# Layer-B Q/K/V projection: the RMS factor applied at PSUM evacuation, and the start-up order and PSUM tags of the forget-gate and first Q/K gemms

A Trainium2 kernel in Tile, reviewed for correctness before it was run.

## The reference

~~~python
import jax, jax.numpy as jnp
from jax import lax
import numpy as np
D_MODEL = 1024
BATCH = 1
SEQ = 1024
DEPTH = 2
N_META = 16
HEAD_DIM = 64
A_Q_HEADS = D_MODEL // HEAD_DIM
A_KV_HEADS = A_Q_HEADS // 4
IDX_HEADS = 8
IDX_DIM = 64
B_HEADS = D_MODEL // HEAD_DIM
D_FF = 4 * D_MODEL
BLOCK = 128
TOPK_MAX = 256
ROPE_THETA = 10000.0
EPS = 1e-6
N_A = DEPTH // 2
N_B = DEPTH - N_A
A_Q_W = A_Q_HEADS * HEAD_DIM
A_KV_W = A_KV_HEADS * HEAD_DIM
IDX_Q_W = IDX_HEADS * IDX_DIM
A_SPLITS = (A_Q_W, A_Q_W + A_KV_W, A_Q_W + 2 * A_KV_W,
            A_Q_W + 2 * A_KV_W + IDX_Q_W, A_Q_W + 2 * A_KV_W + IDX_Q_W + IDX_DIM)
A_IN_W = A_SPLITS[-1] + IDX_HEADS
B_W = B_HEADS * HEAD_DIM
KV_IN_W = 2 * B_W + B_HEADS
kernel_name = "yoco_dsa_fox_hybrid"
def rms_norm(x, g):
    xf = x.astype(jnp.float32)
    y = xf * lax.rsqrt(jnp.mean(xf * xf, axis=-1, keepdims=True) + EPS)
    return (y * g.astype(jnp.float32)).astype(x.dtype)
def rope_tables(T, dim):
    inv = 1.0 / (ROPE_THETA ** (jnp.arange(0, dim, 2, dtype=jnp.float32) / dim))
    ang = jnp.arange(T, dtype=jnp.float32)[:, None] * inv[None, :]
    return jnp.cos(ang), jnp.sin(ang)
def rope(x, cos, sin):
    x1, x2 = jnp.split(x, 2, axis=-1)
    c = cos[None, :, None, :]
    s = sin[None, :, None, :]
    return jnp.concatenate([x1 * c - x2 * s, x1 * s + x2 * c], axis=-1).astype(x.dtype)
def sq_relu_mlp(x, w1, w2):
    h = jax.nn.relu(x @ w1)
    return (h * h) @ w2
def dsa_attention(h, w_in, q_gain, k_gain, w_out, cos, sin, topk):
    B, T, _ = h.shape
    R = A_Q_HEADS // A_KV_HEADS
    nblk = T // BLOCK
    q, k, v, qi, ki, wi = jnp.split(h @ w_in, list(A_SPLITS), axis=-1)
    q = rope(rms_norm(q.reshape(B, T, A_Q_HEADS, HEAD_DIM), q_gain), cos, sin)
    k = rope(rms_norm(k.reshape(B, T, A_KV_HEADS, HEAD_DIM), k_gain), cos, sin)
    v = v.reshape(B, T, A_KV_HEADS, HEAD_DIM)
    qi = rope(qi.reshape(B, T, IDX_HEADS, IDX_DIM), cos, sin)
    ki = rope(ki[:, :, None, :], cos, sin)[:, :, 0, :]
    wi = wi.astype(jnp.float32) * (IDX_HEADS ** -0.5 * IDX_DIM ** -0.5)
    qb = q.reshape(B, nblk, BLOCK, A_KV_HEADS, R, HEAD_DIM)
    qib = qi.reshape(B, nblk, BLOCK, IDX_HEADS, IDX_DIM)
    wib = wi.reshape(B, nblk, BLOCK, IDX_HEADS)
    key_pos = jnp.arange(T)
    scale = HEAD_DIM ** -0.5
    def per_seq(args):
        qb_s, qib_s, wib_s, k_s, v_s, ki_s = args
        def per_block(bargs):
            blk, q_blk, qi_blk, w_blk = bargs
            qpos = blk * BLOCK + jnp.arange(BLOCK)
            causal = key_pos[None, :] <= qpos[:, None]
            logits = jnp.einsum('qhd,sd->qhs', qi_blk, ki_s,
                                preferred_element_type=jnp.float32)
            score = jnp.einsum('qh,qhs->qs', w_blk, jax.nn.relu(logits))
            score = jnp.where(causal, score, -jnp.inf)
            _, idx = lax.top_k(score, topk)
            valid = idx <= qpos[:, None]
            k_sel = k_s[idx]
            v_sel = v_s[idx]
            s = jnp.einsum('qgrd,qkgd->qgrk', q_blk, k_sel,
                           preferred_element_type=jnp.float32) * scale
            s = jnp.where(valid[:, None, None, :], s, -jnp.inf)
            p = jax.nn.softmax(s, axis=-1).astype(v_s.dtype)
            return jnp.einsum('qgrk,qkgd->qgrd', p, v_sel)
        return lax.map(per_block, (jnp.arange(nblk), qb_s, qib_s, wib_s))
    o = lax.map(per_seq, (qb, qib, wib, k, v, ki))
    return o.reshape(B, T, A_Q_W) @ w_out
def shared_kv(h, w_kv, f_bias, k_gain):
    B, T, _ = h.shape
    k, v, fl = jnp.split(h @ w_kv, [B_W, 2 * B_W], axis=-1)
    k = rms_norm(k.reshape(B, T, B_HEADS, HEAD_DIM), k_gain)
    v = v.reshape(B, T, B_HEADS, HEAD_DIM)
    log_f = jax.nn.log_sigmoid(fl.astype(jnp.float32) + f_bias.astype(jnp.float32))
    c = jnp.cumsum(log_f, axis=1).transpose(0, 2, 1)
    return k, v, c
def fox_attention(h, w_q, q_gain, w_out, k, v, c):
    B, T, _ = h.shape
    q = rms_norm((h @ w_q).reshape(B, T, B_HEADS, HEAD_DIM), q_gain)
    scale = HEAD_DIM ** -0.5
    outs = []
    for blk in range(T // BLOCK):
        q0, q1 = blk * BLOCK, (blk + 1) * BLOCK
        s = jnp.einsum('bqhd,bshd->bhqs', q[:, q0:q1], k[:, :q1],
                       preferred_element_type=jnp.float32) * scale
        decay = c[:, :, q0:q1, None] - c[:, :, None, :q1]
        causal = jnp.arange(q0, q1)[:, None] >= jnp.arange(q1)[None, :]
        s = jnp.where(causal, s + decay, -jnp.inf)
        p = jax.nn.softmax(s, axis=-1).astype(v.dtype)
        outs.append(jnp.einsum('bhqs,bshd->bqhd', p, v[:, :q1]))
    o = jnp.concatenate(outs, axis=1)
    return o.reshape(B, T, B_W) @ w_out
def setup_inputs(seed: int = 0) -> dict:
    key = jax.random.key(seed)
    ks = jax.random.split(key, 18)
    def dense(k, shape, fan_in, scale=1.0):
        return jax.random.normal(k, shape, jnp.float32) * (scale * fan_in ** -0.5)
    def gain(k, shape):
        return 1.0 + 0.02 * jax.random.normal(k, shape, jnp.float32)
    kv_kv = dense(ks[11], (D_MODEL, 2 * B_W), D_MODEL)
    kv_f = dense(ks[17], (D_MODEL, B_HEADS), D_MODEL, 0.25)
    return {
        "x": jax.random.normal(ks[0], (BATCH, SEQ, D_MODEL), jnp.float32),
        "meta_tokens": jax.random.normal(ks[1], (N_META, D_MODEL), jnp.float32),
        "attn_norm": gain(ks[2], (DEPTH, D_MODEL)),
        "mlp_norm": gain(ks[3], (DEPTH, D_MODEL)),
        "mlp_w1": dense(ks[4], (DEPTH, D_MODEL, D_FF), D_MODEL),
        "mlp_w2": dense(ks[5], (DEPTH, D_FF, D_MODEL), D_FF),
        "a_w_in": dense(ks[6], (N_A, D_MODEL, A_IN_W), D_MODEL),
        "a_q_gain": gain(ks[7], (N_A, HEAD_DIM)),
        "a_k_gain": gain(ks[8], (N_A, HEAD_DIM)),
        "a_w_out": dense(ks[9], (N_A, A_Q_W, D_MODEL), A_Q_W),
        "kv_norm": gain(ks[10], (D_MODEL,)),
        "kv_w": jnp.concatenate([kv_kv, kv_f], axis=1),
        "kv_f_bias": jax.random.uniform(ks[12], (B_HEADS,), jnp.float32, 1.0, 4.0),
        "kv_k_gain": gain(ks[13], (HEAD_DIM,)),
        "b_w_q": dense(ks[14], (N_B, D_MODEL, B_W), D_MODEL),
        "b_q_gain": gain(ks[15], (N_B, HEAD_DIM)),
        "b_w_out": dense(ks[16], (N_B, B_W, D_MODEL), B_W),
    }
def reference(x, meta_tokens, attn_norm, mlp_norm, mlp_w1, mlp_w2,
              a_w_in, a_q_gain, a_k_gain, a_w_out,
              kv_norm, kv_w, kv_f_bias, kv_k_gain,
              b_w_q, b_q_gain, b_w_out):
    B, S, D = x.shape
    T = S + N_META
    Tp = -(-T // BLOCK) * BLOCK
    meta = jnp.broadcast_to(meta_tokens.astype(x.dtype)[None], (B, N_META, D))
    h = jnp.concatenate([meta, x], axis=1)
    h = jnp.pad(h, ((0, 0), (0, Tp - T), (0, 0)))
    cos, sin = rope_tables(Tp, HEAD_DIM)
    topk = min(TOPK_MAX, S // 4)
    shared = None
    for i in range(DEPTH):
        hn = rms_norm(h, attn_norm[i])
        if i < N_A:
            h = h + dsa_attention(hn, a_w_in[i], a_q_gain[i], a_k_gain[i], a_w_out[i],
                                  cos, sin, topk)
        else:
            if i == N_A:
                shared = shared_kv(rms_norm(h, kv_norm), kv_w, kv_f_bias, kv_k_gain)
            j = i - N_A
            h = h + fox_attention(hn, b_w_q[j], b_q_gain[j], b_w_out[j],
                                  shared[0], shared[1], shared[2])
        h = h + sq_relu_mlp(rms_norm(h, mlp_norm[i]), mlp_w1[i], mlp_w2[i])
    return h[:, N_META:N_META + S]
_drawn_inputs = setup_inputs
def setup_inputs(seed=0):
    import zlib
    import numpy as np
    out = dict(_drawn_inputs(seed))
    spreads = {}
    factors = {'attn_norm': 3.578,
     'a_q_gain': 8.0,
     'a_k_gain': 8.0,
     'kv_norm': 8.0,
     'kv_k_gain': 8.0,
     'b_q_gain': 8.0}
    for name, (base, spread) in spreads.items():
        noise = np.random.default_rng([zlib.crc32(name.encode()), seed]).standard_normal(out[name].shape)
        drawn = base * np.exp(spread * noise) if base else spread * noise
        out[name] = __import__('jax').numpy.asarray(drawn.astype(out[name].dtype))
    for name, factor in factors.items():
        out[name] = (out[name] * factor).astype(out[name].dtype)
    return out
~~~

## The kernel before

This version deadlocked:

~~~text
DeadlockException: Deadlock detected!
Tile h2_22493 (needed by I-22494, InstDMACopy from kernel.py::1324) is waiting for a slot of tag 'A' of pool 'big' (bufs=1); all of that tag's slots are held by xhb_14790.
Tile bvs2_16841 (needed by I-16842, InstMemset from kernel.py::1146) is waiting for a slot of tag 'bvs' of pool 'bw' (bufs=2); all of that tag's slots are held by bvs0_15229, bvs1_15896.
Tile wh47_15198 (needed by I-15202, InstActivation from kernel.py::131) is waiting for a slot of tag 'wh' of pool 'wp' (bufs=2); all of that tag's slots are held by wh45_14893, wh46_14926.
Tile ps506_14932 (needed by I-14933, InstMatmult from kernel.py::181) is waiting for a slot of tag 'ps' of pool 'ps0' (bufs=4); all of that tag's slots are held by ps502_14825, ps503_14826, ps504_14827, ps505_14899.
Tile wr49_15590 (needed by I-15593, InstDMACopy from kernel.py::145) is waiting for a slot of tag 'wr' of pool 'wp' (bufs=2); all of that tag's slots are held by wr47_15197, wr48_15357.
If the tiles on a line above must be live at the same time, raise bufs= for their tag or give some of them another tag.
  line 1364, in kernel: with _tile.TileContext(nc) as tc:
~~~

Parts that the change does not touch are left out, as marked.

~~~python
import math
from contextlib import ExitStack
from itertools import islice
import concourse.bass as bass
import concourse.tile as tile
from concourse import mybir
from concourse.masks import make_identity
from concourse._compat import with_exitstack
F32 = mybir.dt.float32
F32R = mybir.dt.float32r
I32 = mybir.dt.int32
AF = mybir.ActivationFunctionType
OP = mybir.AluOpType
PSUM = bass.MemoryType.PSUM
P = 128
D = 1024
NK = D // P
SEQ = 1024
NMETA = 16
T = SEQ + NMETA
NB = SEQ // P
NW = NB + 1
HD = 64
AH = 16
AG = 4
IH = 8
FF = 4096
TOPK = 256
EPS = 1e-6
NEG = -1.0e30
FAR = -3.0e38
FMIN = -(2.0 - 2.0 ** -23) * 2.0 ** 127
QW, KW = 1024, 256
CH_A = ((0, 348), (348, 346), (694, 346))
CH_Q = ((NMETA, 342), (NMETA + 342, 342), (NMETA + 684, 340))
CH_B = ((NMETA, 512), (NMETA + 512, 512))
CH_V = ((0, NMETA + 256), (NMETA + 256, 256), (NMETA + 512, 256), (NMETA + 768, 256))
SQW = 348
HMAX = T // 2
LOOKB = 2
PACE = 1.0
JORD = (3, 2, 1, 0)
ROPE_POOL = tuple(f"q{i}" for i in range(8)) + ("k0", "k1")
WHOLE_B = 4
LAGB = (6, 3)
FILLS = (7, 8, 7, 8)
BPB = (1, 1, 1, 1, 1, 1, 2, 2)
L = [NMETA + P * (b + 1) for b in range(NB)]
SC_OFF = {}
# ... lines 50 to 53 left out
SC_W = _o
SPARE = NK * T - SC_W
WIN = [(0, NMETA)] + [(NMETA + P * b, P) for b in range(NB)]
VWIN = [(P * b, P) for b in range(NB)] + [(SEQ, NMETA)]
Q0 = P - 32
ACT_SET = (3, 4, 6)
LAG = 2
K0 = L[3]
KA = 512
# ... lines 63 to 83 left out
def trunk(ctx: ExitStack, tc: tile.TileContext, x, meta_tokens, attn_norm, mlp_norm, mlp_w1, mlp_w2,
# ... lines 85 to 89 left out
    cst = ctx.enter_context(tc.tile_pool(name="cst", bufs=1))
    psum = {}
    def open_banks(name, sizes=None):
        psum.pop("wide", None)
        psum["n"] = sizes or {"ps": 4, "pt": 3, "po": 1, "pw": 2}
        psum["p"] = tc.alloc_tile_pool(name=name, bufs=1, space=PSUM, reuse_waits="tile")
    open_banks("psa", {"ps": 2, "pw": 3})
    wp = ctx.enter_context(tc.tile_pool(name="wp", bufs=2))
    big = ctx.enter_context(tc.tile_pool(name="big", bufs=1))
    n_ps = [0]
    def wide():
        n_ps[0] += 1
        return psum["p"].tile([P, 1024], F32, tag="pw", name=f"ps{n_ps[0]}", bufs=psum["n"].get("pw", 2))
    def bank(tag="ps"):
# ... lines 104 to 110 left out
        return psum["p"].tile([P, 512], F32, tag=tag, name=f"ps{n_ps[0]}", bufs=psum["n"][tag])
    nc.scalar.preload_act_table_set("natural_log_exp_and_others")
    ident = cst.tile([P, P], F32, name="ident")
    make_identity(nc, ident)
    sel = cst.tile([P, P], F32, name="sel")
    nc.vector.memset(sel, 0.0)
    nc.vector.memset(sel[0:HD, 0:HD], -0.5 / HD)
    nc.vector.memset(sel[HD:P, HD:P], -0.5 / HD)
    sel2 = cst.tile([P, 2], F32, name="sel2")
# ... lines 120 to 122 left out
    ones = cst.tile([P, P], F32, name="ones")
    nc.vector.memset(ones, -0.5 / D)
    eps = cst.tile([P, 1], F32, name="eps")
    nc.vector.memset(eps, EPS)
    gains = cst.tile([P, 6], F32, name="gains")
    G_AQ, G_AK, G_BK, G_BQ = (gains[:, i:i + 1] for i in range(4))
    ng = cst.tile([P, 4, NK], F32, name="ng")
    def copy(dst, src, scale=1.0):
        nc.scalar.activation(dst, src, AF.Copy, scale=scale)
    def f32(ap):
        return ap.bitcast(F32)
    def split(hi, lo, src, pool=False):
        copy(hi, src)
        (nc.gpsimd if pool else nc.vector).tensor_tensor(lo, src, f32(hi), OP.subtract)
    n_w = [0]
    def w_tiles():
        n_w[0] += 1
        i = n_w[0]
        return (wp.tile([P, NK, P], F32, tag="wr", name=f"wr{i}"), wp.tile([P, NK, P], F32R, tag="wh", name=f"wh{i}"),
                wp.tile([P, NK, P], F32R, tag="wl", name=f"wl{i}"))
    def weights(w, c0, n, r0=0, gain=None, pool=False):
        raw, wh, wl = w_tiles()
        nc.sync.dma_start(raw[:, :, 0:n], w[r0:r0 + D, c0:c0 + n].rearrange("(k p) m -> p k m", p=P))
        if gain is not None:
            nc.gpsimd.tensor_tensor(raw[:, :, 0:n], raw[:, :, 0:n],
                                    gain.rearrange("p (k o) -> p k o", o=1).to_broadcast([P, NK, n]), OP.mult)
        split(wh[:, :, 0:n], wl[:, :, 0:n], raw[:, :, 0:n], pool)
        return wh, wl
    def wide_weights(w, c0, gain=None):
        out_ = []
        for half in range(2):
            raw, wh, wl = (t.rearrange("p k m -> p (k m)").rearrange("p (k m) -> p k m", k=NK // 2) for t in w_tiles())
            nc.sync.dma_start(raw, w[half * 512:half * 512 + 512, c0:c0 + 256].rearrange("(k p) m -> p k m", p=P))
            if gain is not None:
                g = gain[:, 4 * half:4 * half + 4]
                nc.gpsimd.tensor_tensor(raw, raw, g.rearrange("p (k o) -> p k o", o=1).to_broadcast([P, NK // 2, 256]),
                                        OP.mult)
            split(wh, wl, raw)
            out_.append((wh, wl))
        return out_
    def gemm(w, c0, n, xh, xl, chunks, evac, r0=0, gain=None, pool=False):
        wh, wl = weights(w, c0, n, r0, gain, pool)
        outs = [bank("pt" if n_w[0] % 2 else "ps") for _ in chunks]
        for k in range(NK):
            for j, (a, b) in enumerate(((wh, xh), (wh, xl), (wl, xh))):
                for o, (s, m) in zip(outs, chunks):
                    nc.tensor.matmul(o[0:n, 0:m], a[:, k, 0:n], b[:, k, s:s + m],
                                     start=(k == 0 and j == 0), stop=(k == NK - 1 and j == 2))
            if k == NK - 1:
                evac([(o, s, m) for o, (s, m) in zip(outs, chunks)])
            yield
    def gemm_c(w, c0, n, xh, xl, chunks, evac, gain=None, pool=False, fine=False):
        wh, wl = weights(w, c0, n, 0, gain, pool)
        post = None
        for s, m in chunks:
            o = bank()
            for k in range(NK):
                for j, (a, b) in enumerate(((wh, xh), (wh, xl), (wl, xh))):
                    nc.tensor.matmul(o[0:n, 0:m], a[:, k, 0:n], b[:, k, s:s + m],
                                     start=(k == 0 and j == 0), stop=(k == NK - 1 and j == 2))
                if fine and k in (2, 5):
                    if post is not None:
                        post()
                        post = None
                    yield
            if post is not None:
                post()
            post = evac(o, s, m)
            yield
        if post is not None:
            post()
    def gemm_v(w, c0, xh, xl, evac, gain=None):
        ws = wide_weights(w, c0, gain)
        for t, (t0, n) in enumerate(VWIN):
            o = bank()
            for half, (wh, wl) in enumerate(ws):
                for k in range(NK // 2):
                    for j, (a, b) in enumerate(((xh, wh), (xl, wh), (xh, wl))):
                        nc.tensor.matmul(o[0:n, 0:256], a[:, 4 * half + k, t0:t0 + n], b[:, k, :],
                                         start=(half == 0 and k == 0 and j == 0),
                                         stop=(half == 1 and k == NK // 2 - 1 and j == 2))
            evac(t, n, o)
            yield
    def weave(*gs):
        live = [[g[0], g[1], 0, g[2] if len(g) > 2 else 1.0] for g in gs]
        while live:
            x = min(live, key=lambda q: (q[2] + 0.5) / max(q[1], 0.01) * q[3])
            if next(x[0], "end") == "end":
                live.remove(x)
            x[2] += 1
    def run(g):
        for _ in g:
            pass
    def pump(g, n):
        for _ in range(n):
            if next(g, "end") == "end":
                return False
        return True
    def chain(*gs):
        for g in gs:
            yield from g
    def newton(y, v, y2):
        nc.vector.scalar_tensor_tensor(y2, v, -0.5 * EPS, y2, OP.add, OP.mult)
        nc.vector.scalar_tensor_tensor(y, y2, 1.5, y, OP.add, OP.mult)
    def rsqrt_small(v, y, y2):
        nc.scalar.activation(y2, v, AF.Ln)
        nc.scalar.activation(y, y2, AF.Exp, scale=-0.5)
        nc.vector.tensor_tensor(y2, y, y, OP.mult)
        nc.vector.tensor_tensor(y2, y2, v, OP.mult)
        nc.vector.tensor_scalar(y2, y2, -0.5, 1.5, OP.mult, OP.add)
        nc.vector.tensor_tensor(y, y, y2, OP.mult)
    n_hn = [0]
    HWID = SQW
    def head_norm(hp, o, s, m, gain, dst, sqt, nb, ee=None):
        n_hn[0] += 1
        i = n_hn[0]
        src = o[:, 0:m]
        sq = sqt[:, 0:m]
        nc.scalar.activation(sq, src, AF.Square)
        return lambda: head_norm_rest(hp, i, src, sq, s, m, gain, dst, nb, ee)
    def head_norm_rest(hp, i, src, sq, s, m, gain, dst, nb, ee):
        ss = bank("pt" if ee is None else "ps")
        nc.tensor.matmul(ss[:, 0:m], sel, sq, start=True, stop=True)
        v = ss[:, 0:m]
        ln = hp.tile([P, HWID], F32, tag="ln", name=f"ln{i}", bufs=1)[:, 0:m]
        y = hp.tile([P, HWID], F32, tag="y", name=f"y{i}", bufs=1)[:, 0:m]
        if ee is None:
            nc.scalar.activation(ln, v, AF.Ln, bias=eps, scale=-2.0)
        else:
            vs = sq
            nc.vector.tensor_tensor(vs, v, ee[:, s:s + m], OP.add)
            nc.scalar.activation(ln, vs, AF.Ln, scale=-2.0)
        nc.scalar.activation(y, ln, AF.Exp, scale=-0.5)
        if ee is None:
            nc.scalar.activation(ln, y, AF.Square)
            nc.vector.scalar_tensor_tensor(ln, v, -0.5 * EPS, ln, OP.add, OP.mult)
        else:
            nc.gpsimd.tensor_tensor(ln, y, y, OP.mult)
            nc.vector.tensor_tensor(ln, vs, ln, OP.mult)
        nc.vector.scalar_tensor_tensor(y, ln, 1.5, y, OP.add, OP.mult)
        nc.vector.scalar_tensor_tensor(dst, src, gain, y, OP.mult, OP.mult)
    FULL = [P, NK, T]
    s3 = big.tile([P, IH, T], F32R, tag="A", name="qis")
    scb = big.tile(FULL, F32, tag="B", name="sc")
    sc = scb.rearrange("p k t -> p (k t)")
# ... lines 268 to 270 left out
    ajunk = spare[:, 2 * T:2 * T + L[6] // 2].bitcast(mybir.dt.bfloat16)
    sqa = spare[:, 2 * T + L[6] // 2:3 * T + L[6] // 2]
    bias0 = sqa
    def scs(b):
        return sc[:, SC_OFF[b]:SC_OFF[b] + L[b]]
    att_in = tc.alloc_tile_pool(name="att_in", bufs=1, reuse_waits="tile")
    tri = att_in.tile([P, P], F32, name="tri")
    nc.vector.memset(tri, 0.0)
    nc.gpsimd.affine_select(out=tri, in_=tri, pattern=[[-1, P]], compare_op=OP.is_ge, fill=NEG,
                            base=0, channel_multiplier=1)
    xst = att_in.tile([P, NW, AG, P], F32, tag="va", name="xst")
    ka = att_in.tile([P, AG // 2, T], F32, name="ka")
    s8 = att_in.tile([P, 3, NW * AH], F32, name="s8")
    xp = tc.alloc_tile_pool(name="xp", bufs=1, reuse_waits="tile")
    xh = xp.tile(FULL, F32R, name="xh")
    xl = xp.tile(FULL, F32R, name="xl")
# ... lines 287 to 290 left out
    x_st = att_in.tile([P, NW, 4], F32, name="x_st")
    def prenorm():
        for t, (t0, n) in enumerate(WIN):
            xt = vaf[:, t % 4 * D:t % 4 * D + D]
            nc.sync.dma_start(xt[0:n], x_rows(t))
            if t == 0:
                nc.sync.dma_start(gB, attn_norm[0:1, :].to_broadcast([P, D]))
            ss, v, y, y2 = (x_st[0:n, t, i:i + 1] for i in range(4))
            nc.scalar.activation(xsq[0:n], xt[0:n], AF.Square, accum_out=ss)
            nc.scalar.activation(v, ss, AF.Ln, bias=eps[0:n], scale=1.0 / D)
            nc.scalar.activation(y, v, AF.Exp, scale=-0.5)
            nc.vector.tensor_scalar(v, ss, -0.5 / D, None, OP.mult)
            nc.vector.tensor_tensor(y2, y, y, OP.mult)
            newton(y, v, y2)
            nc.vector.scalar_tensor_tensor(xt[0:n], xt[0:n], y, gB[0:n], OP.mult, OP.mult)
            pt = wide().rearrange("p (k q) -> p k q", k=NK)
            for k in range(NK):
                nc.tensor.transpose(pt[:, k, 0:n], xt[0:n, k * P:(k + 1) * P], ident[0:n, 0:n])
            split(xh[:, :, t0:t0 + n], xl[:, :, t0:t0 + n], pt[:, :, 0:n])
            yield
    w_in = a_w_in[0]
    with tc.tile_pool(name="inw", bufs=2, reuse_waits="tile") as iw:
        rc = iw.tile([P, T], F32, name="rc", bufs=1)
        rs = iw.tile([P, T], F32, name="rs", bufs=1)
        def rope(src, dst, rows, name, s, m):
            rot = iw.tile([P, HWID], F32, tag="rot", name=f"rot{name}_{s}", bufs=3)[0:rows, 0:m]
# ... lines 317 to 320 left out
            nc.gpsimd.tensor_tensor(rot, rot, sn, OP.mult)
            nc.gpsimd.tensor_tensor(src, src, c, OP.mult)
            (nc.gpsimd if name in ROPE_POOL else nc.vector).tensor_tensor(dst, src, rot, OP.add)
        trifar = iw.tile([P, P], F32, name="trifar", bufs=1)
        nc.vector.memset(trifar, 0.0)
        nc.gpsimd.affine_select(out=trifar, in_=trifar, pattern=[[-1, P]], compare_op=OP.is_ge, fill=FAR,
                                base=0, channel_multiplier=1)
        kih = iw.tile([P, T], F32R, name="kih", bufs=1)
        kil = iw.tile([P, T], F32R, name="kil", bufs=1)
        wsg = iw.tile([P, NB, IH], F32, name="wsg", bufs=1)
        wab = iw.tile([P, NB, IH], F32, name="wab", bufs=1)
        def raw_tile(name, s):
            return iw.tile([P, HWID], F32, tag="raw", name=f"raw_{name}_{s}", bufs=5)
        def ends(s):
            return s == CH_A[-1][0]
        def ki_evac(o, s, m):
            raw = raw_tile("ki", s)
            cs = slice(s, s + m)
            copy(raw[0:HD, 0:m], o[0:HD, 0:m])
            copy(wi[:, cs], o[HD:HD + IH, 0:m])
            rope(raw, raw[0:HD, 0:m], HD, "ki", s, m)
            split(kih[0:HD, cs], kil[0:HD, cs], raw[0:HD, 0:m])
            nc.sync.dma_start(f32(kih[HD:P, cs]), f32(kih[0:HD, cs]))
            nc.sync.dma_start(f32(kil[HD:P, cs]), f32(kil[0:HD, cs]))
            bs = [b for b in range(1, NB) if s < L[b] <= s + m]
            b0, b1 = bs[0], bs[-1] + 1
            def post():
                wt = bank("pt")
                for b in bs:
                    t0 = NMETA + P * b
                    nc.tensor.transpose(wt[:, b * IH:b * IH + IH], wi[:, t0:t0 + P], ident[0:IH, 0:IH])
                wv = wt[:, b0 * IH:b1 * IH].rearrange("p (b h) -> p b h", h=IH)
                sg, ab = wsg[:, b0:b1], wab[:, b0:b1]
# ... lines 354 to 357 left out
        def qi_evac(mi):
            def evac(o, s, m):
                raw = raw_tile(f"qi{mi}", s)
                copy(raw[:, 0:m], o[:, 0:m])
                rope(raw, raw[:, 0:m], P, f"qi{mi}", s, m)
                e, o = s3[:, 2 * mi, s:s + m], s3[:, 2 * mi + 1, s:s + m]
                r0, r1 = raw[0:HD, 0:m], raw[HD:P, 0:m]
                copy(e[0:HD], r0)
                copy(o[HD:P], r1)
                nc.vector.tensor_tensor(e[HD:P], r0, f32(e[0:HD]), OP.subtract)
                nc.vector.tensor_tensor(o[0:HD], r1, f32(o[HD:P]), OP.subtract)
            return evac
        def k_evac(mi):
            def evac(o, s, m):
                raw = raw_tile(f"k{mi}", s)
                rest = head_norm(iw, o, s, m, G_AK, raw[:, 0:m], sqa[:, s:], 1)
                def post():
                    rest()
                    rope(raw, ka[:, mi, s:s + m], P, f"k{mi}", s, m)
                return post
            return evac
        def v_evac(t, n, o):
            split(va[0:n, t, :, 0:HD], va[0:n, t, :, HD:P], o[0:n, 0:KW].rearrange("p (g d) -> p g d", d=HD))
        rqb, qas = [], []
        def q_evac(mi):
            def evac(o, s, m):
                raw = raw_tile(f"q{mi}", s)
                nc.scalar.activation(sqa[:, s:s + m], o[:, 0:m], AF.Square)
                copy(raw[:, 0:m], o[:, 0:m], G_AQ)
                if mi == 0 and s == 0:
                    qas.append(big.tile(FULL, F32, tag="A", name="qa"))
                rope(raw, qas[0][:, mi, s:s + m], P, f"q{mi}", s, m)
                if not ends(s):
                    return None
                def post():
                    for t, (t0, n) in enumerate(WIN):
                        nc.tensor.matmul(rqb[0][:, t * AH + 2 * mi:t * AH + 2 * mi + 2], sqa[:, t0:t0 + P], sel2,
                                         start=True, stop=True)
                return post
            return evac
        def scores(b):
            sb = scs(b)
            t0 = NMETA + P * b
            for h in range(IH):
                for cs in pairs_of(L[b]):
                    s, m = cs[0]
                    c = len(cs)
                    o = wide().rearrange("p (c q) -> p c q", c=2)
                    for i, (s1, _) in enumerate(cs):
                        nc.tensor.matmul(o[:, i, 0:m], s3[:, h, t0:t0 + P], kih[:, s1:s1 + m], start=True, stop=False)
                        nc.tensor.matmul(o[:, i, 0:m], s3[:, h, t0:t0 + P], kil[:, s1:s1 + m], start=False, stop=True)
                    tm = o[:, 0:c, 0:m]
                    nc.scalar.activation(tm, tm, AF.Relu, scale=wab[:, b, h:h + 1])
                    dst = sb[:, s:s + c * m].rearrange("p (c q) -> p c q", c=c)
                    if h == 0:
# ... lines 413 to 418 left out
        cand = att_in.tile([P, 2, NB], I32, name="cand")
        cnt = att_in.tile([P, 2, NB], F32, name="cnt", bufs=1)
        dlt = att_in.tile([P, NB], I32, name="dlt", bufs=1)
        dlt8 = att_in.tile([P, 3, 8], F32, name="dlt8", bufs=1)
        one = att_in.tile([P, NB], I32, name="one", bufs=1)
# ... lines 424 to 474 left out
        def mask(b, th):
# ... lines 476 to 486 left out
            nc.gpsimd.tensor_tensor(sb[:, n - P:], sb[:, n - P:], tri, OP.add)
        def a_gemm(c0, n, evac, chunks=CH_A, fine=False, pool=True):
            return gemm_c(w_in, c0, n, xh, xl, chunks, evac, pool=pool, fine=fine)
        QI = QW + 2 * KW
# ... lines 491 to 504 left out
        va = att_in.tile([P, NW, AG, P], F32R, tag="va", name="va")
# ... lines 506 to 530 left out
    with tc.tile_pool(name="atw", bufs=2, reuse_waits="tile") as aw:
        ks1 = aw.tile([P, AG, 2, T - KA], F32R, name="ks1", bufs=1)
        pbuf = [aw.tile([P, T], F32, name=f"pb{i}", bufs=1) for i in range(8)]
        pm = aw.tile([NMETA, AH * NMETA + P], F32, name="pm", bufs=1)
        thr_ = [aw.tile([P, 2, 4 * (P - Q0)], F32R, name=f"thr{i}", bufs=1) for i in range(2)]
        for t in thr_:
            nc.gpsimd.memset(f32(t), 0.0)
        thm = aw.tile([NMETA, 2, AH * NMETA], F32R, name="thm", bufs=1)
        qsm = aw.tile([P, AH, NMETA], F32R, name="qsm", bufs=1)
        qs_ = [aw.tile([P, AH, P], F32R, name=f"qs{i}", bufs=1) for i in range(2)]
        ks0 = aw.tile([P, AG, 2, KA], F32R, name="ks0", bufs=1)
        def k_stack(ks, s, e):
            for g in range(AG):
# ... lines 544 to 547 left out
                nc.sync.dma_start(f32(ks[o0:o1, g, :, d]), f32(ks[p0_:p1_, g, :, d]))
        def q_stack(t0, qs):
            qb = qa[:, :, t0:t0 + qs.shape[-1]]
            copy(qs[0:HD, 0::2], qb[0:HD])
# ... lines 552 to 556 left out
        k_stack(ks0, 0, L[1])
        def pv_out(po, g, t0, n, name):
            pov = po[:, 0:4 * n].rearrange("p (i e q) -> p i e q", i=2, e=2)
            for c0, e in ((0, 0), (HD, 1)):
# ... lines 561 to 563 left out
        def meta_block():
            qs = q_stack(0, qsm)
            o = bank()
            M = NMETA
# ... lines 568 to 574 left out
            st = aw.tile([M, 2, AH], F32, name="stm", bufs=1)
# ... lines 576 to 605 left out
        def unit(b, g, qs, pr):
            n = L[b]
            bias = bias0 if b == 0 else scs(b)
            mx = aw.tile([P, 4], F32, tag="mx", name=f"mx{b}_{g}")
            nm = aw.tile([P, 4, 4], F32, tag="nm", name=f"nm{b}_{g}", bufs=3)
# ... lines 611 to 647 left out
        LOOK = 2
        WHOLE = (2,) * NB
# ... lines 650 to 652 left out
        def pv_stream(units):
            steps = [(b, g, pr, kb) for b, g, pr in units for kb in range(b + 2)]
            ths = {}
            def front(i):
# ... lines 657 to 674 left out
                th = aw.tile([P, 2, 512], F32 if full else F32R, tag="th", name=f"th{i}", bufs=3)
# ... lines 676 to 722 left out
    ep = tc.alloc_tile_pool(name="ep", bufs=1, reuse_waits="tile")
    def mean_square(acc, chunks):
        for s, m in chunks:
            ss = bank()
# ... lines 727 to 731 left out
    def op_tile(pool, tag, name, n):
        return pool.tile([P, n, 2, 4 * HMAX], F32R, tag=tag, name=name)
    def normed(h, s0, H, half, gain, y, st, ops):
        a = s0 + half * H
        for j in range(4):
# ... lines 737 to 743 left out
    def project_out(att, w, h, s0, H, gain, resid, y, st, ops, name):
        pcs = pieces(H)
        with tc.tile_pool(name=f"op{name}", bufs=1, reuse_waits="tile") as op:
            hl = []
            for half in range(2):
                a = s0 + half * H
                ah = op.tile([P, NK, HMAX], F32R, name=f"ah{name}{half}")
                al = op.tile([P, NK, HMAX], F32R, name=f"al{name}{half}")
                hl.append((ah, al, a))
            sq = ep.tile([P, 2, HMAX], F32, tag="sq", name=f"osq{name}")
            def out_evac(half, mi):
                a = s0 + half * H
                def evac(outs):
                    for o, s, m in outs:
                        nc.vector.tensor_tensor(h[:, mi, a + s:a + s + m], h[:, mi, a + s:a + s + m], o[:, 0:m], OP.add)
# ... lines 759 to 823 left out
    def mlp(att, w_out, h, layer, s0, H, tag, gain, resid, after):
        pcs = pieces(H)
        NP, W0 = len(pcs), pcs[0][1]
        NPAIR = FF // 256
        w1, w2 = mlp_w1[layer], mlp_w2[layer]
        with tc.tile_pool(name=f"st{layer}", bufs=1, reuse_waits="tile") as sp:
            st = [sp.tile([P, 4, HMAX], F32, tag=f"st{layer}{j}", name=f"st{layer}{j}") for j in range(3)]
# ... lines 831 to 834 left out
            y = ep.tile([P, T], F32, tag="acc", name=f"rn{layer}")
            project_out(att, w_out, h, s0, H, gain, resid, y, st, [ops[A11], ops[A12]], "ao"[layer])
            psum["p"].release()
            with tc.tile_pool(name=f"mlp{layer}", bufs=1, reuse_waits="tile") as mp, \
                    tc.tile_pool(name=f"psm{layer}", bufs=1, space=PSUM, reuse_waits="tile") as pm_:
                n_acc = [0]
                free, tag_of = [0, 1, 2, 3], {}
                def accum():
                    n_acc[0] += 1
                    t = pm_.tile([P, 2, 512], F32, tag=f"acc{free[0]}", name=f"ac{layer}_{n_acc[0]}")
# ... lines 845 to 875 left out
                q11 = ep.tile([P, 2, HMAX], F32, tag="sq", name=f"q11_{layer}")
# ... lines 877 to 879 left out
                def w_op(src):
                    i = n_g[0]
                    n_g[0] += 1
                    g = wp.tile([P, 2, 4, P], F32R, tag=("wh", "wl")[i % 2], name=f"g{layer}_{i}", bufs=2)
# ... lines 884 to 886 left out
                def w_raw(n):
# ... lines 888 to 895 left out
                    r1 = pool.tile([P, 4, 256], F32, tag=tg, name=f"ra{layer}_{n}", bufs=1 + (pool is wp))
                    r2 = mp.tile([P, 4, 256], F32, tag="raw2", name=f"rb{layer}_{n}", bufs=3)
# ... lines 898 to 920 left out
                ORDER = (A11, A12, S1, S2, S4, S3, A22)
                loads, staged = {}, []
                def fetch(blk, k):
                    if "ld" not in late:
                        late["ld"] = sp.tile([P, 4, HMAX], F32, tag=f"st{layer}2", name=f"ld{layer}")
# ... lines 926 to 945 left out
                def pair(n):
# ... lines 947 to 966 left out
                    def q(i):
                        if "q" not in late:
                            late["q"] = sp.tile([P, 4, HMAX], F32, tag=f"st{layer}1", name=f"q_{layer}")
                            late["qs"] = ep.tile([P, 2, HMAX], F32, tag="acc", name=f"qs_{layer}")
# ... lines 971 to 1024 left out
                    def p4():
                        product(a, op(6), ops[A22], False, True)
                        if up:
                            u2, u3 = q(0), q(1)
                            s1, s2 = (late["qs"][:, i, 0:H] for i in range(2))
                            if "c" not in late:
                                late["c"] = sp.tile([P, 4, HMAX], F32, tag=f"st{layer}0", name=f"c_{layer}")
# ... lines 1032 to 1050 left out
                for p in (one[0], one[1], two[0], two[1]):
                    p()
                t2 = op_tile(ep, "xl", f"opb{layer}", 2)
                t3 = op_tile(mp, "op3", f"opc{layer}", 3)
                ops.update({S1: view(t2, 0), S2: view(t2, 1), S3: view(t3, 0), S4: view(t3, 1), A22: view(t3, 2)})
# ... lines 1056 to 1067 left out
                for n in range(2, 2 * NPAIR, 2):
# ... lines 1069 to 1076 left out
                    if n >= 2 * NPAIR - 4:
                        for i in range(4):
                            after(mp, lambda: done(accum()), 2 * (n % 4) + i)
        open_banks(f"ps{layer}")
    ht = big.tile(FULL, F32, tag="B", name="ht")
    xb = {}
    hsp = tc.dram_tile([P, NK, T], F32, name="hsp")
    def to_b(mp, accum, mi):
        if mi == 0:
            xb["acc"] = ep.tile([P, T], F32, tag="acc", name="acc1")
            nc.scalar.activation(xb["acc"], ht[:, mi], AF.Square)
        else:
            sq = ep.tile([P, T], F32, tag="sq", name=f"fsq{mi}")
            nc.scalar.activation(sq, ht[:, mi], AF.Square)
            nc.gpsimd.tensor_tensor(xb["acc"], xb["acc"], sq, OP.add)
        nc.sync.dma_start(hsp[:, mi, NMETA:], ht[:, mi, NMETA:])
    mlp(qa, a_w_out[0], ht, 0, 0, T // 2, "A", ng[:, 0], x_transposed, to_b)
    vb_ = xb["acc"]
    xb["h"] = big.tile(FULL, F32R, tag="A", name="xhb")
    xb["l"] = ep.tile(FULL, F32R, tag="xl", name="xlb")
    for k in range(NK):
        split(xb["h"][:, k], xb["l"][:, k], ht[:, k])
    xh, xl = xb["h"], xb["l"]
    cdr = tc.dram_tile([AH, T], F32, name="cdr")
    G_KV, G_ATT = ng[:, 2], ng[:, 3]
    with tc.tile_pool(name="bw", bufs=2, reuse_waits="tile") as bw:
        F0, F1 = 96, 112
        rt = bw.tile([P, 3, NW], F32, name="rt", bufs=1)
        rtok = rt[:, 1]
        cq = bw.tile([P, NB, AH], F32, name="cq", bufs=1)
        sqb = ep.tile([P, T], F32, tag="sq", name="sqb")
        z = bw.tile([P, T], F32, tag="kr", name="z")
        c8 = bw.tile([P, T], F32, tag="kr", name="c8")
        fb = bw.tile([P, 1], F32, name="fb", bufs=1)
        zz, cc, vv, yy = z[F0:F1], c8[F0:F1], vb_[F0:F1], sqb[F0:F1]
        def f_evac(outs):
            for o, s, m in outs:
                nc.vector.tensor_tensor(zz[:, s:s + m], o[F0:F1, 0:m], yy[:, s:s + m], OP.mult)
            nc.vector.tensor_scalar(zz, zz, fb[F0:F1], None, OP.add)
            nc.vector.scalar_tensor_tensor(cc, zz, -1.0, zz, OP.mult, OP.min)
            nc.scalar.activation(cc, cc, AF.Exp)
            nc.scalar.activation(cc, cc, AF.Ln, bias=1.0)
            nc.vector.scalar_tensor_tensor(zz, zz, 0.0, cc, OP.min, OP.subtract)
            nc.vector.tensor_tensor_scan(cc, zz, zz, 0.0, OP.add, OP.min)
            nc.vector.tensor_scalar(cc, cc, -8.0, None, OP.mult)
            nc.sync.dma_start(cdr, cc)
        def c_columns():
            ct = bank()
            for b in range(NB):
                t0 = NMETA + P * b
                nc.tensor.transpose(ct[:, b * AH:b * AH + AH], cc[:, t0:t0 + P], ident[F0:F1, F0:F1])
            copy(cq, ct[:, 0:NB * AH].rearrange("p (b h) -> p b h", h=AH), -1.0)
        forget = gemm(kv_w, 2 * D + AH - F1, F1, xh, xl, CH_A, f_evac, gain=G_KV)
        pump(forget, NK - 1)
        kr = {}
        def sq_tile():
            i = n_hn[0] % 2
            return sqb[:, i * SQW:i * SQW + SQW]
        def bk_evac(mi):
            def evac(o, s, m):
                if s == 0:
                    kr[mi] = bw.tile([P, T], F32, tag="kr", name=f"kr{mi}")
                return head_norm(bw, o, s, m, G_BK, kr[mi][:, s:s + m], sq_tile(), 2, vb_)
            return evac
        vst = {}
        def bv_evac(t):
            def evac(o, s, m):
                if s == 0:
                    vst[t] = bw.tile([P, NW, 2, P], F32R, tag="bvs", name=f"bvs{t}")
                    nc.gpsimd.memset(f32(vst[t][:, 0]), 0.0)
                raw = sqb[:, 2 * SQW:2 * SQW + m]
                copy(raw, o[:, 0:m])
                return lambda: v_rest(t, raw, s, m)
            return evac
        def v_rest(t, raw, s, m):
            pt = bank().rearrange("p (j q) -> p j q", j=4)
            ws = [(w, t0, n) for w, (t0, n) in enumerate(WIN) if s <= t0 < s + m]
            for j, (w, t0, n) in enumerate(ws):
                nc.tensor.transpose(pt[0:n, j, :], raw[:, t0 - s:t0 - s + n], ident)
            for j, (w, t0, n) in enumerate(ws):
                src = pt[0:n, j].rearrange("p (i d) -> p i d", i=2)
                hi, lo = vst[t][0:n, w, :, 0:HD], vst[t][0:n, w, :, HD:P]
                copy(hi, src, rtok[0:n, w:w + 1])
                nc.vector.scalar_tensor_tensor(lo, src, rtok[0:n, w:w + 1], f32(hi), OP.mult, OP.subtract)
        qb_ = big.tile(FULL, F32, tag="B", name="qb")
        def bq_evac(mi):
            def evac(o, s, m):
                return head_norm(bw, o, s, m, G_BQ, qb_[:, mi, s:s + m], sq_tile(), 2, vb_)
            return evac
        def q_gemm(t):
            return gemm_c(b_w_q[0], t * P, P, xh, xl, CH_Q, bq_evac(t), gain=G_ATT, fine=True)
        def k_gemm(t):
            return gemm_c(kv_w, t * P, P, xh, xl, CH_A, bk_evac(t), gain=G_KV, fine=True)
        def v_gemm(t):
            return gemm_c(kv_w, D + t * P, P, xh, xl, CH_V, bv_evac(t), gain=G_KV, fine=True)
        def qkv(t):
            return chain(q_gemm(t), k_gemm(t), v_gemm(t))
        q0, k0 = q_gemm(0), k_gemm(0)
        pump(q0, 3)
        pump(k0, 3)
        nc.sync.dma_start(fb[F0:F1], kv_f_bias.rearrange("(p o) -> p o", o=1))
        mean_square(vb_, CH_A)
        for c in range(3):
            pt = bank().rearrange("p (j q) -> p j q", j=4)
            for j in range(3):
                t0, n = WIN[3 * c + j]
                nc.tensor.transpose(pt[:, j, :], vb_[:, t0:t0 + P], ident)
            nc.vector.tensor_copy(rt[:, 0, 3 * c:3 * c + 3], pt[:, 0:3, 0])
        rsqrt_small(rt[:, 0], rt[:, 1], rt[:, 2])
        rsqrt_small(vv, yy, zz)
        nc.vector.tensor_scalar(vb_, vb_, -0.5 * EPS, None, OP.mult)
        run(forget)
        run(chain(q0, k0))
        c_columns()
        run(v_gemm(0))
        def stage_0(h):
            t = h // 2
            a0, a1 = HD * (h % 2), HD * (h % 2) + HD
            o0, o1 = HD - a0, P - a0
            ks = bw.tile([P, 2, K0], F32R, tag="bk0", name=f"bk0{h}")
            split(ks[a0:a1, 0], ks[a0:a1, 1], kr[t][a0:a1, 0:K0])
            nc.sync.dma_start(f32(ks[o0:o1]), f32(ks[a0:a1]))
            cb = bw.tile([P, T], F32, tag="bcb", name=f"bcb{h}", bufs=1)
            nc.sync.dma_start(cb, cdr[h:h + 1, :].to_broadcast([P, T]))
            return ks, cb, stage_q(h, 0)
        def stage_1(h):
# ... lines 1203 to 1205 left out
            ks = bw.tile([P, 2, 512], F32R, tag="bk1", name=f"bk1{h}", bufs=1)
            split(ks[a0:a1, 0], ks[a0:a1, 1], kr[t][a0:a1, K0:])
            nc.sync.dma_start(f32(ks[o0:o1]), f32(ks[a0:a1]))
            return ks, stage_q(h, 1)
        def stage_q(h, half):
            a0, a1 = HD * (h % 2), HD * (h % 2) + HD
            o0, o1 = HD - a0, P - a0
            qs = bw.tile([P, 512], F32R, tag=f"bq{half}", name=f"bq{h}_{half}", bufs=1)
            q = qb_[a0:a1, h // 2, NMETA + 512 * half:NMETA + 512 * half + 512]
            copy(qs[a0:a1], q)
            nc.vector.tensor_tensor(qs[o0:o1], q, f32(qs[a0:a1]), OP.subtract)
            return qs
        def fox_unit(h, half, st, pr):
            mx = bw.tile([P, 4, 4], F32, tag="bmx", name=f"bmx{h}_{half}")
            nm = bw.tile([P, 4, 4], F32, tag="bnm", name=f"bnm{h}_{half}", bufs=3)
# ... lines 1221 to 1223 left out
            for j in JORD:
                b = 4 * half + j
                n = L[b]
                pr[j] = pj = bw.tile([P, n], F32, tag=f"bp{b}", name=f"bp{b}_{h}", bufs=BPB[b])
                nc.gpsimd.tensor_scalar(pj, cb[:, 0:n], 1.0, cq[:, b, h:h + 1], OP.mult, OP.add)
                nc.gpsimd.affine_select(out=pj[:, n - P:], in_=pj[:, n - P:], pattern=[[-1, P]], compare_op=OP.is_ge,
                                        fill=NEG, base=0, channel_multiplier=1)
                cs = key_chunks(b)
                for ci, (s, m) in enumerate(cs):
                    o = bank()
                    ks = st[s >= K0][0]
                    ko = s - K0 if s >= K0 else s
                    for v in range(2):
                        nc.tensor.matmul(o[:, 0:m], qs[:, j * P:j * P + P], ks[:, v, ko:ko + m],
                                         start=(v == 0), stop=(v == 1))
                    dst = nm[:, 0, j:j + 1] if ci == len(cs) - 1 else mx[:, j, ci:ci + 1]
# ... lines 1240 to 1255 left out
        def fox_stream(units):
            steps = [(h, half, pr, kb) for h, half, pr in units for kb in range(4 * half + 5)]
            ths = {}
            def front(i):
# ... lines 1260 to 1267 left out
                th = bw.tile([P, 2, 512], F32 if full else F32R, tag="bth", name=f"bth{h}_{half}_{kb}", bufs=LOOKB + 1)
# ... lines 1269 to 1321 left out
    h2 = big.tile(FULL, F32, tag="A", name="h2")
    for mi in range(NK):
        nc.sync.dma_start(h2[:, mi, NMETA:], hsp[:, mi, NMETA:])
    def to_out(mp, accum, mi):
        ot = mp.tile([P, NB, P], F32, tag="raw2", name=f"ot{mi}", bufs=3)
# ... lines 1327 to 1336 left out
_INS = ["x", "meta_tokens", "attn_norm", "mlp_norm", "mlp_w1", "mlp_w2", "a_w_in", "a_q_gain", "a_k_gain",
        "a_w_out", "kv_norm", "kv_w", "kv_f_bias", "kv_k_gain", "b_w_q", "b_q_gain", "b_w_out"]
_OUT = (1, 1024, 1024)
# ... lines 1340 to 1349 left out
def kernel(**inputs):
# ... lines 1351 to 1359 left out
    for name, a in named:
        arrays[f"in_{name}_dram"] = a
        args.append(nc.dram_tensor(f"in_{name}_dram", a.shape, _mybir.dt.from_np(a.dtype), kind="ExternalInput").ap())
    args.append(nc.dram_tensor("out_0_dram", _OUT, _mybir.dt.float32, kind="ExternalOutput").ap())
# ... lines 1364 to 1368 left out
~~~

## The change

The change computes the per-token RMS factor of the second layer once, as a row vector broadcast over all partitions in `vb_`. Q, K, V and the forget logits are multiplied by it as they leave PSUM, so the head norm uses the plain epsilon form and the per-token `rt`/`rtok` transposes go away. The forget gemm moves to the `pt` banks, and the first Q and K gemms pause after two steps. That leaves `ps` banks free for the mean-square matmuls that produce the factor.

~~~diff
--- before.py
+++ after.py
@@ -159,11 +159,11 @@
                                         OP.mult)
             split(wh, wl, raw)
             out_.append((wh, wl))
         return out_
-    def gemm(w, c0, n, xh, xl, chunks, evac, r0=0, gain=None, pool=False):
+    def gemm(w, c0, n, xh, xl, chunks, evac, r0=0, gain=None, pool=False, tag=None):
         wh, wl = weights(w, c0, n, r0, gain, pool)
-        outs = [bank("pt" if n_w[0] % 2 else "ps") for _ in chunks]
+        outs = [bank(tag or ("pt" if n_w[0] % 2 else "ps")) for _ in chunks]
         for k in range(NK):
             for j, (a, b) in enumerate(((wh, xh), (wh, xl), (wl, xh))):
                 for o, (s, m) in zip(outs, chunks):
                     nc.tensor.matmul(o[0:n, 0:m], a[:, k, 0:n], b[:, k, s:s + m],
@@ -232,34 +232,31 @@
         nc.vector.tensor_scalar(y2, y2, -0.5, 1.5, OP.mult, OP.add)
         nc.vector.tensor_tensor(y, y, y2, OP.mult)
     n_hn = [0]
     HWID = SQW
-    def head_norm(hp, o, s, m, gain, dst, sqt, nb, ee=None):
+    def head_norm(hp, o, s, m, gain, dst, sqt, r=None, raw=False):
         n_hn[0] += 1
         i = n_hn[0]
         src = o[:, 0:m]
         sq = sqt[:, 0:m]
+        if r is not None:
+            nc.vector.tensor_tensor(dst, src, r[:, s:s + m], OP.mult)
+        elif raw:
+            copy(dst, src)
+        if raw or r is not None:
+            src = dst
         nc.scalar.activation(sq, src, AF.Square)
-        return lambda: head_norm_rest(hp, i, src, sq, s, m, gain, dst, nb, ee)
-    def head_norm_rest(hp, i, src, sq, s, m, gain, dst, nb, ee):
-        ss = bank("pt" if ee is None else "ps")
+        return lambda: head_norm_rest(hp, i, src, sq, s, m, gain, dst, r)
+    def head_norm_rest(hp, i, src, sq, s, m, gain, dst, r):
+        ss = bank("pt" if r is None else "ps")
         nc.tensor.matmul(ss[:, 0:m], sel, sq, start=True, stop=True)
         v = ss[:, 0:m]
         ln = hp.tile([P, HWID], F32, tag="ln", name=f"ln{i}", bufs=1)[:, 0:m]
         y = hp.tile([P, HWID], F32, tag="y", name=f"y{i}", bufs=1)[:, 0:m]
-        if ee is None:
-            nc.scalar.activation(ln, v, AF.Ln, bias=eps, scale=-2.0)
-        else:
-            vs = sq
-            nc.vector.tensor_tensor(vs, v, ee[:, s:s + m], OP.add)
-            nc.scalar.activation(ln, vs, AF.Ln, scale=-2.0)
+        nc.scalar.activation(ln, v, AF.Ln, bias=eps, scale=-2.0)
         nc.scalar.activation(y, ln, AF.Exp, scale=-0.5)
-        if ee is None:
-            nc.scalar.activation(ln, y, AF.Square)
-            nc.vector.scalar_tensor_tensor(ln, v, -0.5 * EPS, ln, OP.add, OP.mult)
-        else:
-            nc.gpsimd.tensor_tensor(ln, y, y, OP.mult)
-            nc.vector.tensor_tensor(ln, vs, ln, OP.mult)
+        nc.scalar.activation(ln, y, AF.Square)
+        nc.vector.scalar_tensor_tensor(ln, v, -0.5 * EPS, ln, OP.add, OP.mult)
         nc.vector.scalar_tensor_tensor(y, ln, 1.5, y, OP.add, OP.mult)
         nc.vector.scalar_tensor_tensor(dst, src, gain, y, OP.mult, OP.mult)
     FULL = [P, NK, T]
     s3 = big.tile([P, IH, T], F32R, tag="A", name="qis")
@@ -369,9 +366,9 @@
             return evac
         def k_evac(mi):
             def evac(o, s, m):
                 raw = raw_tile(f"k{mi}", s)
-                rest = head_norm(iw, o, s, m, G_AK, raw[:, 0:m], sqa[:, s:], 1)
+                rest = head_norm(iw, o, s, m, G_AK, raw[:, 0:m], sqa[:, s:])
                 def post():
                     rest()
                     rope(raw, ka[:, mi, s:s + m], P, f"k{mi}", s, m)
                 return post
@@ -1100,16 +1097,14 @@
     cdr = tc.dram_tile([AH, T], F32, name="cdr")
     G_KV, G_ATT = ng[:, 2], ng[:, 3]
     with tc.tile_pool(name="bw", bufs=2, reuse_waits="tile") as bw:
         F0, F1 = 96, 112
-        rt = bw.tile([P, 3, NW], F32, name="rt", bufs=1)
-        rtok = rt[:, 1]
         cq = bw.tile([P, NB, AH], F32, name="cq", bufs=1)
         sqb = ep.tile([P, T], F32, tag="sq", name="sqb")
         z = bw.tile([P, T], F32, tag="kr", name="z")
         c8 = bw.tile([P, T], F32, tag="kr", name="c8")
         fb = bw.tile([P, 1], F32, name="fb", bufs=1)
-        zz, cc, vv, yy = z[F0:F1], c8[F0:F1], vb_[F0:F1], sqb[F0:F1]
+        zz, cc, yy = z[F0:F1], c8[F0:F1], vb_[F0:F1]
         def f_evac(outs):
             for o, s, m in outs:
                 nc.vector.tensor_tensor(zz[:, s:s + m], o[F0:F1, 0:m], yy[:, s:s + m], OP.mult)
             nc.vector.tensor_scalar(zz, zz, fb[F0:F1], None, OP.add)
@@ -1125,9 +1120,9 @@
             for b in range(NB):
                 t0 = NMETA + P * b
                 nc.tensor.transpose(ct[:, b * AH:b * AH + AH], cc[:, t0:t0 + P], ident[F0:F1, F0:F1])
             copy(cq, ct[:, 0:NB * AH].rearrange("p (b h) -> p b h", h=AH), -1.0)
-        forget = gemm(kv_w, 2 * D + AH - F1, F1, xh, xl, CH_A, f_evac, gain=G_KV)
+        forget = gemm(kv_w, 2 * D + AH - F1, F1, xh, xl, CH_A, f_evac, gain=G_KV, tag="pt")
         pump(forget, NK - 1)
         kr = {}
         def sq_tile():
             i = n_hn[0] % 2
@@ -1135,34 +1130,34 @@
         def bk_evac(mi):
             def evac(o, s, m):
                 if s == 0:
                     kr[mi] = bw.tile([P, T], F32, tag="kr", name=f"kr{mi}")
-                return head_norm(bw, o, s, m, G_BK, kr[mi][:, s:s + m], sq_tile(), 2, vb_)
+                return head_norm(bw, o, s, m, G_BK, kr[mi][:, s:s + m], sq_tile(), vb_)
             return evac
         vst = {}
         def bv_evac(t):
             def evac(o, s, m):
                 if s == 0:
                     vst[t] = bw.tile([P, NW, 2, P], F32R, tag="bvs", name=f"bvs{t}")
                     nc.gpsimd.memset(f32(vst[t][:, 0]), 0.0)
                 raw = sqb[:, 2 * SQW:2 * SQW + m]
-                copy(raw, o[:, 0:m])
+                nc.vector.tensor_tensor(raw, o[:, 0:m], vb_[:, s:s + m], OP.mult)
                 return lambda: v_rest(t, raw, s, m)
             return evac
         def v_rest(t, raw, s, m):
             pt = bank().rearrange("p (j q) -> p j q", j=4)
             ws = [(w, t0, n) for w, (t0, n) in enumerate(WIN) if s <= t0 < s + m]
             for j, (w, t0, n) in enumerate(ws):
                 nc.tensor.transpose(pt[0:n, j, :], raw[:, t0 - s:t0 - s + n], ident)
-            for j, (w, t0, n) in enumerate(ws):
-                src = pt[0:n, j].rearrange("p (i d) -> p i d", i=2)
-                hi, lo = vst[t][0:n, w, :, 0:HD], vst[t][0:n, w, :, HD:P]
-                copy(hi, src, rtok[0:n, w:w + 1])
-                nc.vector.scalar_tensor_tensor(lo, src, rtok[0:n, w:w + 1], f32(hi), OP.mult, OP.subtract)
+            vt = vst[t].rearrange("p w i d -> p (w i) d")
+            for j0, j1, n in ((0, 1, NMETA), (1, 3, P)) if s == 0 else ((0, len(ws), P),):
+                src = pt[0:n, j0:j1].rearrange("p w (i d) -> p (w i) d", i=2)
+                w = slice(2 * ws[j0][0], 2 * ws[j1 - 1][0] + 2)
+                split(vt[0:n, w, 0:HD], vt[0:n, w, HD:P], src)
         qb_ = big.tile(FULL, F32, tag="B", name="qb")
         def bq_evac(mi):
             def evac(o, s, m):
-                return head_norm(bw, o, s, m, G_BQ, qb_[:, mi, s:s + m], sq_tile(), 2, vb_)
+                return head_norm(bw, o, s, m, G_BQ, qb_[:, mi, s:s + m], sq_tile(), vb_)
             return evac
         def q_gemm(t):
             return gemm_c(b_w_q[0], t * P, P, xh, xl, CH_Q, bq_evac(t), gain=G_ATT, fine=True)
         def k_gemm(t):
@@ -1171,21 +1166,18 @@
             return gemm_c(kv_w, D + t * P, P, xh, xl, CH_V, bv_evac(t), gain=G_KV, fine=True)
         def qkv(t):
             return chain(q_gemm(t), k_gemm(t), v_gemm(t))
         q0, k0 = q_gemm(0), k_gemm(0)
-        pump(q0, 3)
-        pump(k0, 3)
+        pump(q0, 2)
+        pump(k0, 2)
         nc.sync.dma_start(fb[F0:F1], kv_f_bias.rearrange("(p o) -> p o", o=1))
         mean_square(vb_, CH_A)
-        for c in range(3):
-            pt = bank().rearrange("p (j q) -> p j q", j=4)
-            for j in range(3):
-                t0, n = WIN[3 * c + j]
-                nc.tensor.transpose(pt[:, j, :], vb_[:, t0:t0 + P], ident)
-            nc.vector.tensor_copy(rt[:, 0, 3 * c:3 * c + 3], pt[:, 0:3, 0])
-        rsqrt_small(rt[:, 0], rt[:, 1], rt[:, 2])
-        rsqrt_small(vv, yy, zz)
-        nc.vector.tensor_scalar(vb_, vb_, -0.5 * EPS, None, OP.mult)
+        nc.scalar.activation(c8, vb_, AF.Ln)
+        nc.scalar.activation(z, c8, AF.Exp, scale=-0.5)
+        nc.vector.tensor_tensor(c8, z, z, OP.mult)
+        nc.vector.tensor_tensor(c8, c8, vb_, OP.mult)
+        nc.vector.tensor_scalar(c8, c8, -0.5, 1.5, OP.mult, OP.add)
+        nc.vector.tensor_tensor(vb_, z, c8, OP.mult)
         run(forget)
         run(chain(q0, k0))
         c_columns()
         run(v_gemm(0))
~~~

## The check

The check is the build for the chip, then a run in the instruction-level simulator with its race detector on. The run must end, and the outputs must be finite and agree with the reference within bounds. The ways it can end:

A. it passes
B. a data race: two accesses to the same memory (SBUF, PSUM or DRAM) that nothing orders, a PSUM bank conflict among them
C. a semaphore race: a wait that different increments can meet, or an increment or clear that is not ordered with a wait and can change what the wait sees
D. deadlock or hang: instructions wait on each other for ever, whether the build finds the cycle, the simulator stops, or the run times out
E. NaN or inf turns up in an output or on the way
F. wrong values: finite, but they differ from the reference by more than the check allows
G. a read of memory that was never written or still holds another tile's data, or an access out of bounds
H. the build refuses the kernel: no space, an operand or instruction that the hardware rules do not allow, or a check of the builder such as low-precision accumulation
I. the chip stops the program with an error

## The review, before the run

**PSUM slots at start-up (highest risk).** The old run held `ps502`–`ps504` for forget and `ps505` for q0, so `ps506` for k0 had no slot. Forget could not evacuate, because its factor needed `mean_square`, whose banks come after `ps506` in tag order.

- `tag="pt"` now puts forget's three chunks on exactly the three `pt` banks.
- `pump(q0, 2)` and `pump(k0, 2)` stop at the `k in (2,5)` yields, each with one `ps` bank and no evacuation.
- `mean_square` has two free `ps` banks for three chunks. Its third chunk waits only for the first chunk's evacuation.
- `f_evac` then has `vb_`, and the `pt` banks come free.
- 4 `ps` + 3 `pt` + 1 `po` is 8 banks.

**Weight slots.** `wp` has two buffers, while forget (paused at k=7), q0 and k0 want three `wh`/`wl` sets. Forget's last matmuls need only their own weights and already allocated banks, so they can be scheduled early and release the set. The old report shows this: `wh45` and `wh46` were held, so forget's `wh44` had been released.

**`kr` slots (2).** First writes come in the order `c8`, `z`, `kr0`.
- `z` is last read by `tensor_tensor_scan` in `f_evac`, which does not depend on k0, so `kr0` gets that slot.
- `c8` lasts until `c_columns` and the `cdr` DMA, before `kr1`.
- `kr[mi]` and `qb_` are first written at evacuation rather than in the post step. That is one generator step earlier and closes no cycle. `qb_` needs `ht` released, whose last readers are the earlier split, square and `hsp` copies.

**Order of `vb_`.** No evacuation is emitted before `nc.vector.tensor_tensor(vb_, z, c8, OP.mult)`. `yy = vb_[F0:F1]` is read only in `run(forget)`. Tile tracks the in-place write.

**Numerics.**
- The old code took `Ln` of `vb_` directly and used `-0.5 * EPS * vb_` as the head epsilon, so `vb_` is mean square plus epsilon after `mean_square`.
- The new Newton step `z*(1.5-0.5*z*z*v)` is the same as `rsqrt_small`.
- In `head_norm_rest`, `sel` gives −0.5·mean. `Ln(-2v+eps)`, `Exp` and Newton then give the reference head norm of the scaled value.
- `src = dst` makes the final multiply in place and elementwise.
- The layer-A K path (`r=None, raw=False`) keeps its old operations.

**`v_rest` layout.**
- `CH_V` chunk 0 covers windows 0, 1 and 2. The loop handles `(0,1,NMETA)` and `(1,3,P)`, so rows 16–127 of the unwritten part of `pt[:,0]` are never read.
- Later chunks hold two windows each, for example 3 and 4, giving `slice(6,10)`: four entries against four in `src`.
- Strides merge: 128 = 2·64 in `pt`, and 256 = 2·128 in `vst`.
- Each subtract has one PSUM input.

**Scratch.** `sqb` uses 2·348 + 272 = 968 of 1040 columns. Each chunk's post step is emitted before the next evacuation overwrites `raw`, and `sq_tile` alternates. Nothing shown reads an unwritten part of `sqb`.

**Accumulation groups.** The paused q0, k0 and forget groups sit in separate full banks. The Trainium skill's PSUM page limits the clearing by a group's first matmul to its own bank and quadrants, so `mean_square` cannot disturb them.

**Names.** `rt`, `rtok`, `vv` and `nb` have no remaining use in the shown text, and the shown calls to `head_norm` match its new signature.

**Least trust.** The slot balance of the start-up sequence and of the hidden weave after it deserves the least trust. The old build deadlocked before proving the weave. Evacuation now frees Q/K banks sooner, since `head_norm_rest` no longer reads `o`, so pressure on `ps` falls. A smaller doubt is the single-step split and merge in `rearrange("p w (i d) -> p (w i) d", i=2)`.

Chances: A 84%, B 1%, C 1%, D 6%, E 1%, F 3%, G 1%, H 3%, I 0%.

Forecast: A

## The result

The version passed the check. It also gave the right result on a Trainium2 chip.

## Why

**The old cycle, counted.** In code order the generators first run as forget, q0, k0, then `mean_square`.

- In the old report `ps502`–`ps504` were created together, before `wh45`. They are forget's three chunk banks.
- `ps505` follows `wh45` and is q0's. `ps506` follows `wh46` and is k0's, the waiter.
- Forget's weight number was therefore 44. It is even, so `"pt" if n_w[0] % 2 else "ps"` gave it three of the four `ps` slots.
- Forget's evacuation read `yy`, which came from `vb_` after `mean_square`. The banks of `mean_square` stand after `ps506` in the tag's order.
- `ps505` was also held, because the old `head_norm_rest` read `src` in PSUM and needed `vb_` as `ee`.

So `ps506` waited for slots whose holders needed a tile behind `ps506`. The other lines of the report fit as consequences.

**Why the new start-up runs.** `tag="pt"` puts forget on the three `pt` slots. q0 and k0 hold one `ps` slot each, and two are left for the three chunks of `mean_square`. The third chunk reuses a slot once an earlier chunk is evacuated. By count this tag alone breaks the cycle: with forget left on `ps`, even `pump(q0, 2)` would fill the fourth slot, and k0 would wait as before (not run).

**Why the pumps went from 3 to 2.** With `fine=True` the third step of `gemm_c` calls `evac`. The new `head_norm` multiplies there: `nc.vector.tensor_tensor(dst, src, r[:, s:s + m], OP.mult)`. Emitted before `mean_square`, it would read `vb_` while that still holds `acc1`, the per-partition partial sums of squares built in `to_b`. The head norm removes a factor common to a head's rows, but these differ from row to row. For q0 the result would be finite wrong values, in an order the dependency tracker accepts (not run). For k0 the same early evacuation would also make `kr0` the first tile written of tag `kr`, before `c8` and `z`. Then `z` would wait for one of two slots whose holders, `kr0` and `c8`, both need `z`, and by count the build would find a deadlock (not run). Stopping at the two inner yields leaves every evacuation that uses the factor after `nc.vector.tensor_tensor(vb_, z, c8, OP.mult)`.

**Weights and `kr` slots.** Forget's `k = 7` matmuls are emitted after the pumps, yet `wh` has two slots for three sets. In the old report `wh45` and `wh46` are the holders, so forget's set had already been released by reordering. The `kr` tag has two slots, first written as `c8`, `z`, `kr0`. `z` is last read by the scan in `f_evac`, which does not need k0's evacuation, so `kr0` can follow it.

**Numbers.** The inlined steps are those of `rsqrt_small`, applied to the whole row. Multiplying q, k and v by the factor at evacuation lets the head norm use plain `eps`. `src = dst` makes the last multiply elementwise in place.

**`v_rest`.** Window 0 has 16 tokens, so its transpose writes only `pt[0:16, 0, :]`. The tuple `(0, 1, NMETA), (1, 3, P)` keeps the wide read off rows 16–127. A single read of three windows at `P` rows would have touched bytes that this tile never wrote (not run). Later chunks hold two full windows, so four merged `(w i)` entries match on both sides.

**Not settled.** No run changed one part alone. The body of `mean_square` and the weave after `run(v_gemm(0))` are only partly printed, so their slot balance rests on the pass itself.

## On a chip

The Trainium skill, "ScalarE: Activation LUTs", says that `Ln` and `Exp`, on which the new factor in `vb_` is built, are spline fits, with a budget of 400 ULP for `exp`. The Newton step in the code reduces such an error, and the stated result on a Trainium2 chip was right.

## The review in hindsight

The forecast was right. The step that decided it was the slot count under "PSUM slots at start-up". It identified the owners of `ps502`–`ps506` from the old report, placed the `mean_square` banks behind `ps506` in tag order, and showed that forget on `pt` leaves two `ps` slots free.

The line "No evacuation is emitted before `nc.vector.tensor_tensor(vb_, z, c8, OP.mult)`" closed the second real danger, that an evacuation might use `vb_` before it holds the factor.

One step was thinner than the rest. That `kr` and `qb_` are written a generator step earlier "and closes no cycle" was supported for `kr` by the order of `c8`, `z`, `kr0`, and for `qb_` only by a sentence on the readers of `ht`. The review did not separate what the tag change does from what the shorter pumps do, though its facts were enough for it. It rightly gave the partly printed weave as the place of least trust.

## What to carry to other kernels

When a gemm is paused with its PSUM banks held, list the first writes of each tag in code order and check that the tile which lets the holder evacuate does not stand behind a waiter of the same tag. A tag picked by a counter's parity can put all chunks of a paused gemm on the scarce tag, so work out the parity. When a scale moves to the evacuation step, recount how many generator steps run before that scale is computed, because an early evacuation can use the old contents without any error, or take a slot of its destination's tag too soon.
